# A change to a kernel

A Trainium2 kernel in Tile. Each change is traced through the code before it is run; then its result is given, and at the end why.

## The inputs

From the reference program:

~~~python
D_MODEL = 1024
BATCH = 1
SEQ = 1024
DEPTH = 1
N_HEADS_MLA = 8
QK_NOPE_DIM = 64
QK_ROPE_DIM = 32
V_HEAD_DIM = 64
Q_LORA_RANK = 384
KV_LORA_RANK = 256
D_MLA = N_HEADS_MLA * V_HEAD_DIM
N_CONV_GROUPS = 4
CONV_GROUP_DIM = 64
D_CONV = N_CONV_GROUPS * CONV_GROUP_DIM
CONV_WIDTH = 3
N_FOURIER_GROUPS = 4
FOURIER_GROUP_DIM = 64
D_FOURIER = N_FOURIER_GROUPS * FOURIER_GROUP_DIM
D_MIX = D_MLA + D_CONV + D_FOURIER
IN_SPLITS = (Q_LORA_RANK, KV_LORA_RANK, QK_ROPE_DIM, D_CONV, D_CONV, D_CONV, D_FOURIER)
D_IN = sum(IN_SPLITS)
N_EXPERT_GROUPS = 4
EXPERTS_PER_GROUP = 8
TOP_K_IN_GROUP = 2
D_EXPERT = 256
Q_BLOCK = 128
ROPE_THETA = 10000.0
LN_EPS = 1e-5
RMS_EPS = 1e-6
DEEPNORM_ALPHA = (2.0 * DEPTH) ** 0.25
DEEPNORM_BETA = (8.0 * DEPTH) ** -0.25
kernel_name = 'hybrid_mla_conv_fourier_hmoe_deepnorm_encoder'
_drawn_inputs = setup_inputs
def setup_inputs(seed: int = 0) -> dict:
    key = jax.random.key(seed)
    ks = jax.random.split(key, 24)
    f32 = jnp.float32
    L = DEPTH
    def nrm(k, shape, scale):
        return jax.random.normal(k, shape, f32) * scale
    return {
        'x': nrm(ks[0], (BATCH, SEQ, D_MODEL), 1.0),
        'ln_in_g': 1.0 + nrm(ks[1], (D_MODEL,), 0.02),
        'ln_in_b': nrm(ks[2], (D_MODEL,), 0.02),
        'w_in': nrm(ks[3], (L, D_MODEL, D_IN), D_MODEL ** -0.5),
        'g_q': 1.0 + nrm(ks[4], (L, Q_LORA_RANK), 0.02),
        'g_kv': 1.0 + nrm(ks[5], (L, KV_LORA_RANK), 0.02),
        'w_uq': nrm(ks[6], (L, Q_LORA_RANK, N_HEADS_MLA, QK_NOPE_DIM + QK_ROPE_DIM), Q_LORA_RANK ** -0.5),
        'w_ukv': nrm(ks[7], (L, KV_LORA_RANK, N_HEADS_MLA, QK_NOPE_DIM + V_HEAD_DIM), KV_LORA_RANK ** -0.5),
        'w_conv': nrm(ks[8], (L, CONV_WIDTH, D_CONV), CONV_WIDTH ** -0.5),
        'w_out': nrm(ks[9], (L, D_MIX, D_MODEL), DEEPNORM_BETA * D_MIX ** -0.5),
        'ln1_g': 1.0 + nrm(ks[10], (L, D_MODEL), 0.02),
        'ln1_b': nrm(ks[11], (L, D_MODEL), 0.02),
        'w_group': nrm(ks[12], (L, D_MODEL, N_EXPERT_GROUPS), D_MODEL ** -0.5),
        'b_group': nrm(ks[13], (L, N_EXPERT_GROUPS), 0.01),
        'w_router': nrm(ks[14], (L, D_MODEL, N_EXPERT_GROUPS, EXPERTS_PER_GROUP), D_MODEL ** -0.5),
        'b_router': nrm(ks[15], (L, N_EXPERT_GROUPS, EXPERTS_PER_GROUP), 0.01),
        'w_gate': nrm(ks[16], (L, N_EXPERT_GROUPS, EXPERTS_PER_GROUP, D_MODEL, D_EXPERT), D_MODEL ** -0.5),
        'w_up': nrm(ks[17], (L, N_EXPERT_GROUPS, EXPERTS_PER_GROUP, D_MODEL, D_EXPERT), D_MODEL ** -0.5),
        'w_down': nrm(ks[18], (L, N_EXPERT_GROUPS, EXPERTS_PER_GROUP, D_EXPERT, D_MODEL), DEEPNORM_BETA * D_EXPERT ** -0.5),
        'ln2_g': 1.0 + nrm(ks[19], (L, D_MODEL), 0.02),
        'ln2_b': nrm(ks[20], (L, D_MODEL), 0.02),
    }
def setup_inputs(seed=0):
    import zlib
    import numpy as np
    out = dict(_drawn_inputs(seed))
    spreads = {}
    factors = {'g_q': 8.0,
     'g_kv': 8.0,
     'b_group': 23.43,
     'b_router': 23.319,
     'ln2_g': 8.057,
     'ln2_b': 8.361}
    for name, (base, spread) in spreads.items():
        noise = np.random.default_rng([zlib.crc32(name.encode()), seed]).standard_normal(out[name].shape)
        drawn = base * np.exp(spread * noise) if base else spread * noise
        out[name] = jnp.asarray(drawn.astype(out[name].dtype))
    for name, factor in factors.items():
        out[name] = (out[name] * factor).astype(out[name].dtype)
    return out
~~~

## The kernel

This version passes the check below. Parts that the changes do not touch are left out, as marked.

~~~python
import numpy as np
from concourse import bass, mybir
F32 = mybir.dt.float32
F32R = mybir.dt.float32r
BF16 = mybir.dt.bfloat16
I32 = mybir.dt.int32
U32 = mybir.dt.uint32
AF = mybir.ActivationFunctionType
ALU = mybir.AluOpType
AX = mybir.AxisListType
PSUM = bass.MemoryType.PSUM
DRAM = bass.MemoryType.DRAM
P = 128
NTOK = 1024
D = 1024
NT = NTOK // P
KD = D // P
H = 8
QR = 384
KVR = 256
NE = 32
BLK = P
NOV = 15
EMPTY = 4096.0
ALPHA = 2.0 ** 0.25
SCALE = 96 ** -0.5
LN_EPS = 1e-5
RMS_EPS = 1e-6
RF = 4
NF = NTOK // RF
LEAD = 4
HOLD = 2
GA = 6
def constants():
# ... lines 35 to 39 left out
    c["ropec"] = np.ascontiguousarray(np.tile(np.concatenate([cos, cos], 0), (4, 1)).astype(np.float32))
    c["ropes"] = np.ascontiguousarray(np.tile(np.concatenate([-sin, sin], 0), (4, 1)).astype(np.float32))
    b = np.arange(NF).reshape(2, P)
    k2 = np.arange(NF)
    ft = np.zeros((RF, P, 2, 2, NF))
    for k1 in range(RF):
        for be in range(2):
            m = (b[be][:, None] * (k1 + RF * k2)[None, :]) % NTOK
            ph = 2 * np.pi * m / NTOK
            ft[k1, :, be, 0] = np.cos(ph)
            ft[k1, :, be, 1] = -np.sin(ph)
    c["ft"] = ft.astype(np.float32).reshape(RF, P, 4 * NF)
    i = np.arange(64)
    th = 2 * np.pi * ((i[:, None] * i[None, :]) % 64) / 64
# ... lines 54 to 69 left out
def layout(i):
# ... lines 71 to 73 left out
    bc = 672
    order = [w[:, 384:512], w[:, 512:640], w[:, 0:128], w[:, 128:256], w[:, 256:384], w[:, 1440:1568], w[:, 1568:1696]]
    for j in range(2):
        for s in (1, 2, 0):
            lo = bc + 256 * s + 128 * j
            order.append(w[:, lo:lo + 128])
    z["wt"] = np.stack([t.reshape(KD, P, P).transpose(1, 0, 2).reshape(P, KD * P) for t in order])
    wpe = np.concatenate([w[:, 640:672], w[:, 656:672], w[:, 640:656]], 1)
    z["wpe"] = wpe.reshape(KD, P, 64).transpose(1, 0, 2).reshape(P, KD * 64)
    def col(v):
        return v.reshape(-1, P).T
# ... lines 85 to 89 left out
    def wqt(cols):
        return cols.reshape(3, P, P).transpose(1, 0, 2).reshape(P, 3 * P)
    qt = [wqt(wq[:, 2 * hp:2 * hp + 2, :64].reshape(QR, P)) for hp in range(4)]
    qt += [wqt(wq[:, 4 * j:4 * j + 4, 64:].reshape(QR, P)) for j in range(2)]
    z["wq"] = np.stack(qt)
# ... lines 95 to 107 left out
def build(tc, nc, A, dbg=None, stop=None):
    import contextlib
    V, S, G, T = nc.vector, nc.scalar, nc.gpsimd, nc.tensor
    ctx = contextlib.ExitStack()
    cp = ctx.enter_context(tc.tile_pool(name="cp", bufs=1))
    tp = ctx.enter_context(tc.tile_pool(name="tp", bufs=1))
    sp = ctx.enter_context(tc.tile_pool(name="sp", bufs=2))
    dp = ctx.enter_context(tc.tile_pool(name="dp", bufs=1, space=DRAM))
    pp = ctx.enter_context(tc.tile_pool(name="pp", bufs=1, space=PSUM))
    SLOTS = {"W": 7, "H": 16, "L": 10, "O": 8, "M": 6}
    def dump(name, ap):
        if dbg and name in dbg:
            nc.sync.dma_start(A[name], ap)
    def f32(ap):
        return ap.bitcast(F32)
    def big(tag, name, dt=F32, shape=(P, 1024)):
        return tp.tile(list(shape), dt, name=name, tag=tag, bufs=SLOTS[tag])
    def acc(name="acc"):
        return pp.tile([P, 1024], F32, name=name, tag="acc", bufs=3)
    def sm(name="sm"):
        return pp.tile([P, 512], F32, name=name, tag="sm", bufs=2)
    def s2(name, shape=(P, 512)):
        return sp.tile(list(shape), F32, name=name, tag="s2", bufs=4)
    def qtile(name, dt=F32):
        return sp.tile([P, 512], dt, name=name, bufs=1)
    def split(src, hi, lo):
        S.activation(hi, src, AF.Copy)
        V.tensor_sub(lo, src, f32(hi))
    def mm3(out, lh, ll, rh, rl, start, stop):
        T.matmul(out, lh, rh, start=start, stop=False)
        T.matmul(out, lh, rl, start=False, stop=False)
        T.matmul(out, ll, rh, start=False, stop=stop)
    def half(i):
        return slice(512 * i, 512 * i + 512)
    def tok(t):
        return slice(t * P, (t + 1) * P)
    ident = cp.tile([P, P], F32, name="ident")
    nc.scalar.dma_start(ident, A["ident"])
    vec = cp.tile([P, 43], F32, name="vec")
# ... lines 147 to 150 left out
    eps = cp.tile([P, 2], F32, name="eps")
    V.memset(eps[:, 0:1], LN_EPS)
    V.memset(eps[:, 1:2], RMS_EPS)
    ones = cp.tile([P, P], F32, name="ones")
    V.memset(ones, 1.0)
    bd = big("L", "bd", F32, (P, 2 * P))
    negi = cp.tile([NT, NT], F32, name="negi")
    ah_d = dp.tile([NTOK, D], F32, name="ah_d")
    h1_d = dp.tile([NTOK, D], F32, name="h1_d")
    y_d = dp.tile([2 * NTOK, D], F32, name="y_d")
    def stats(src):
        st = sp.tile([P, 2, 6], F32, name="st", bufs=4)
        for j in range(2):
            V.bn_stats(st[:, j], src[:, half(j)])
        mv = sp.tile([P, 2], F32, name="mv", bufs=4)
        V.bn_aggr(mv, st)
        rs = sp.tile([P, 1], F32, name="rs", bufs=4)
        S.activation(rs, mv[:, 1:2], AF.Sqrt, bias=eps[:, 0:1])
        V.reciprocal(rs, rs)
        return mv[:, 0:1], rs
    hh = [big("H", f"hh{k}", F32R) for k in range(KD)]
# ... lines 172 to 174 left out
    def load_w(j):
        n = 512 if j == "pe" else 1024
        raw = big("W", "wr", F32, (P, n))
        nc.sync.dma_start(raw, A["wpe"] if j == "pe" else A["wt"][j])
        wts[j] = [raw, n]
    def split_w(j):
        raw, n = wts[j]
        wh, wl = big("W", "wh", F32R, (P, n)), big("W", "wl", F32R, (P, n))
        split(raw, wh, wl)
        wts[j] = (wh, wl)
# ... lines 185 to 197 left out
    def ln_tile(t):
        mu, rs = stats(xt[t])
        if t % 2 == 0:
            V.tensor_scalar(xt[t], xt[t], mu, rs, op0=ALU.subtract, op1=ALU.mult)
        else:
            nb = sp.tile([P, 1], F32, name="nb")
            V.tensor_scalar(nb, mu, rs, -1.0, op0=ALU.mult, op1=ALU.mult)
            S.activation(xt[t], xt[t], AF.Identity, bias=nb, scale=rs)
    def scaled_residual(t):
        al = big("M", "al")
        G.tensor_tensor(al, xt[t], ag, ALU.mult)
        G.tensor_tensor(al, al, ab, ALU.add)
        nc.sync.dma_start(ah_d[tok(t)], al)
    def transp(hf_, k):
        ps = sm("tr")
        for j in range(4):
            T.transpose(ps[:, tok(j)], xt[4 * hf_ + j][:, tok(k)], ident)
        h = s2("hf")
        S.activation(h, ps, AF.Identity, bias=lnb[:, k:k + 1], scale=lng[:, k:k + 1])
        V.tensor_copy(hh[k][:, half(hf_)], h)
        V.tensor_sub(hl[k][:, half(hf_)], h, f32(hh[k][:, half(hf_)]))
    IP = {}
    def inproj_half(j, i):
        wh, wl = wts[j]
        m = 64 if j == "pe" else P
        if j not in IP:
            IP[j] = acc("ip")
        for k in range(KD):
            mm3(IP[j][:m, half(i)], wh[:, k * m:(k + 1) * m], wl[:, k * m:(k + 1) * m], hh[k][:, half(i)],
                hl[k][:, half(i)], k == 0, k == KD - 1)
    def inproj(j):
        for i in range(2):
            inproj_half(j, i)
        return IP[j]
# ... lines 232 to 244 left out
    for k in range(KD):
        transp(1, k)
    S.activation(ag, ag, AF.Copy, scale=ALPHA)
    S.activation(ab, ab, AF.Copy, scale=ALPHA)
    for t in range(NT):
        scaled_residual(t)
# ... lines 251 to 253 left out
    load_w(1)
    oT = [None] * 8
    fu = []
    def fourier_in(ct, ps):
        fT = big("L", "fT")
        S.activation(fT, ps, AF.Copy)
        av = [big("L", "fa", F32, (P, 4, 256)) for _ in range(2)]
        for t in range(8):
            ps = sm("fc")
            T.matmul(ps[:, :256], fT[:, tok(t)], bd, start=True, stop=True)
            S.activation(av[t // 4][:, t % 4], ps[:, :256], AF.Copy)
        return av
    def butterfly(av):
        x02, x13 = (av[0][:, 0:2], av[1][:, 0:2]), (av[0][:, 2:4], av[1][:, 2:4])
        pm = [big("L", "fp", F32, (P, 2, 2, 256)) for _ in range(2)]
        p_, m_ = pm[0][:, 0], pm[0][:, 1]
        pp_, mm_ = pm[1][:, 0], pm[1][:, 1]
        G.tensor_tensor(p_, x02[0], x02[1], ALU.add)
        G.tensor_tensor(pp_, x13[0], x13[1], ALU.add)
        G.tensor_tensor(m_, x02[0], x02[1], ALU.subtract)
        G.tensor_tensor(mm_, x13[0], x13[1], ALU.subtract)
        u = [big("M", "fu", F32, (P, 2, 2, 256)) for _ in range(2)]
        us = [u[0][:, 0], u[0][:, 1], u[1][:, 0], u[1][:, 1]]
        G.tensor_tensor(us[0], p_, pp_, ALU.add)
        G.tensor_tensor(us[2], p_, pp_, ALU.subtract)
        G.tensor_tensor(us[1][:, :, 0:128], m_[:, :, 0:128], mm_[:, :, 128:256], ALU.subtract)
        G.tensor_tensor(us[1][:, :, 128:256], m_[:, :, 128:256], mm_[:, :, 0:128], ALU.add)
        G.tensor_tensor(us[3][:, :, 0:128], m_[:, :, 0:128], mm_[:, :, 128:256], ALU.add)
        G.tensor_tensor(us[3][:, :, 128:256], m_[:, :, 128:256], mm_[:, :, 0:128], ALU.subtract)
        fu.append(us)
    ft = {}
    def load_ft(k1):
        ft[k1] = big("W", "ftab", F32, (P, 2, 2, NF))
        nc.sync.dma_start(ft[k1].rearrange("p a b n -> p (a b n)"), A["ft"][k1])
    def fourier_out(k1):
        for ct in range(2):
            if oT[6 + ct] is None:
                oT[6 + ct] = big("O", "oF")
            ov = oT[6 + ct].rearrange("p (k r) -> p r k", r=RF)
            ps = sm("fy")
            n = 0
            for be in range(2):
                for ri in range(2):
                    T.matmul(ps[:, :NF], fu[ct][k1][:, be, 128 * ri:128 * ri + 128], ft[k1][:, be, ri], start=n == 0,
                             stop=n == 3)
                    n += 1
            S.activation(ov[:, k1], ps[:, :NF], AF.Copy)
    fa0 = fourier_in(0, IP[5])
    inproj_half(0, 0)
    fa1 = fourier_in(1, IP[6])
    inproj_half(0, 1)
    split_w(1)
    load_w(2)
    class Latent:
        def __init__(self, n):
            self.n, self.cf, self.sq = n, [], None
        def add(self, ps):
            c = big("O", "cf")
            V.tensor_copy(c, ps)
            s = big("O", "sq")
            S.activation(s, ps, AF.Square)
            if self.sq is not None:
                G.tensor_tensor(s, s, self.sq, ALU.add)
            self.sq = s
            self.cf.append(c)
        def norm(self):
            self.rst = big("O", "rst")
            for i in range(2):
                ps = sm("ms")
                T.matmul(ps, ones, self.sq[:, half(i)], start=True, stop=True)
                S.activation(self.rst[:, half(i)], ps, AF.Sqrt, bias=eps[:, 1:2], scale=1.0 / self.n)
                V.reciprocal(self.rst[:, half(i)], self.rst[:, half(i)])
        def done(self):
            out = []
            for c in self.cf:
                V.tensor_mul(c, c, self.rst)
                ch, cl = big("L", "ch", F32R), big("L", "cl", F32R)
                split(c, ch, cl)
                out.append((ch, cl))
            return out
# ... lines 334 to 355 left out
    ropek = [big("O", "ropek", F32, (32, 1024)) for _ in range(2)]
    nc.sync.dma_start(ropek[0], A["ropec"][0:32])
    nc.sync.dma_start(ropek[1], A["ropes"][0:32])
    inproj("pe")
    lq.norm()
# ... lines 361 to 363 left out
    V.tensor_add(kr, kr, k2)
    S.activation(kr, kr, AF.Copy, scale=SCALE)
    krs = big("O", "krs")
    krh, krl = krs[0:32], krs[32:64]
    S.activation(krh.bitcast(F32R), kr, AF.Copy)
    V.tensor_sub(krl, kr, krh)
    split_w(7)
# ... lines 371 to 373 left out
    cvs[0] = big("O", "cs")
    S.activation(cvs[0], IP[7], AF.Copy)
    cq = lq.done()
    split_w(8)
    load_w(9)
    def conv_mid(j, ps):
        up = big("O", "up")
        V.tensor_mul(up, ps, cvs[j])
        y = big("O", "oC")
        V.tensor_scalar(y, up, wconv[:, 3 * j + 1:3 * j + 2], None, op0=ALU.mult)
        V.scalar_tensor_tensor(y[:, 1:], up[:, :NTOK - 1], wconv[:, 3 * j:3 * j + 1], y[:, 1:], op0=ALU.mult, op1=ALU.add)
        V.scalar_tensor_tensor(y[:, :NTOK - 1], up[:, 1:], wconv[:, 3 * j + 2:3 * j + 3], y[:, :NTOK - 1],
                               op0=ALU.mult, op1=ALU.add)
        oT[4 + j] = y
    inproj(8)
    conv_mid(0, IP[8])
    split_w(9)
    load_w(10)
    inproj(9)
    V.tensor_mul(oT[4], IP[9], oT[4])
    split_w(10)
    load_w(11)
    inproj(10)
    cvs[1] = big("O", "cs")
    S.activation(cvs[1], IP[10], AF.Copy)
    split_w(11)
    load_w(12)
# ... lines 401 to 403 left out
    def load_kv(name, tag):
        raw = big("W", name + "r")
        nc.sync.dma_start(raw, A[name])
        rv = raw.rearrange("p (a k c) -> p a k c", k=2, c=P if name == "wk" else 512)
        for k in range(2):
            G.tensor_scalar(rv[:, :, k], rv[:, :, k], gkv[:, k:k + 1], 0.0, op0=ALU.mult, op1=ALU.add)
        h_, l_ = big(tag, name + "h", F32R), big(tag, name + "l", F32R)
        split(raw, h_, l_)
        return h_, l_
    wvh, wvl = load_kv("wv", "W")
    wkh, wkl = load_kv("wk", "M")
    inproj(12)
    V.tensor_mul(oT[5], IP[12], oT[5])
    for n, (ch, cl) in enumerate(ckv + cq):
        dump(f"cn{n}", f32(ch))
# ... lines 419 to 421 left out
    for s in range(2):
        d = {n: big("H", f"{n}{s}", F32R) for n in ("QO", "QOl", "KO", "KOl")}
        d.update(dE)
        sets.append(d)
    vv = [big("H", "v", F32, (P, 2, 512)) for _ in range(4)]
    def const_rows(d, e, zero, one, pe, eng=None):
        eng = eng or G
        for n in ("K" + e, "K" + e + "l", "Q" + e + "l"):
            eng.memset(f32(d[n][zero]), 0.0)
        eng.memset(f32(d["K" + e][one]), 1.0)
        V.tensor_copy(d["K" + e][pe], krh)
        V.tensor_copy(d["K" + e + "l"][pe], krl)
    def qw(j):
        raw = qtile("wqr")[:, :3 * P]
        nc.sync.dma_start(raw, A["wq"][j])
        for k in range(3):
            G.tensor_scalar(raw[:, tok(k)], raw[:, tok(k)], gq[:, k:k + 1], 0.0, op0=ALU.mult, op1=ALU.add)
        wh, wl = qtile("wqh", F32R)[:, :3 * P], qtile("wql", F32R)[:, :3 * P]
        split(raw, wh, wl)
        return wh, wl
    def qproj(w):
        ps = acc("qp")
        for i in range(2):
            for k in range(3):
                mm3(ps[:, half(i)], w[0][:, tok(k)], w[1][:, tok(k)], cq[k][0][:, half(i)], cq[k][1][:, half(i)],
                    k == 0, k == 2)
        return ps
    def qnope(hp, ps):
        d = sets[hp % 2]
        S.activation(d["QE"][0:64], ps[0:64], AF.Copy)
        V.tensor_sub(d["QEl"][0:64], ps[0:64], f32(d["QE"][0:64]))
        S.activation(d["QO"][64:128], ps[64:128], AF.Copy)
        V.tensor_sub(d["QOl"][64:128], ps[64:128], f32(d["QO"][64:128]))
    pes = []
    swap = [(i + 16) % 32 for i in range(32)]
    ropes = {}
    def qpe(ps):
        r1, r2 = big("W", "r1"), big("W", "r2")
        V.tensor_mul(r1, ps, ropes["c"])
        V.stream_shuffle(r2, ps, swap)
        V.tensor_mul(r2, r2, ropes["s"])
        G.tensor_tensor(r1, r1, r2, ALU.add)
        rh, rl = big("M", "rh", F32R), big("M", "rl", F32R)
        split(r1, rh, rl)
        pes.append((rh, rl))
    def place_pe(hp):
        d = sets[hp % 2]
        rh, rl = pes[hp // 2]
        b = 64 * (hp % 2)
        S.activation(d["QE"][64:96], f32(rh[b:b + 32]), AF.Copy)
        V.tensor_copy(d["QEl"][64:96], f32(rl[b:b + 32]))
        S.activation(d["QO"][0:32], f32(rh[b + 32:b + 64]), AF.Copy)
        V.tensor_copy(d["QOl"][0:32], f32(rl[b + 32:b + 64]))
    def kproj(hp):
        ps = acc("kp")
        for i in range(2):
            for k in range(2):
                ks = slice(hp * 256 + k * P, hp * 256 + (k + 1) * P)
                mm3(ps[:, half(i)], wkh[:, ks], wkl[:, ks], ckv[k][0][:, half(i)], ckv[k][1][:, half(i)], k == 0, k == 1)
        return ps
    def knope(hp, ps):
        d = sets[hp % 2]
        for n, r in (("KE", slice(0, 64)), ("KO", slice(64, 128))):
            S.activation(d[n][r], ps[r], AF.Copy, scale=SCALE)
            V.scalar_tensor_tensor(d[n + "l"][r], ps[r], SCALE, f32(d[n][r]), op0=ALU.mult, op1=ALU.subtract)
    def rows(h):
        if h % 2 == 0:
            return slice(0, 104), slice(96, 128), slice(96, 104)
        return slice(0, 128), slice(32, 64), slice(32, 40)
    def operands(h):
        d = sets[(h // 2) % 2]
        e = "E" if h % 2 == 0 else "O"
        return d["Q" + e], d["Q" + e + "l"], d["K" + e], d["K" + e + "l"]
    mxs = {}
    def max_tile(h, t):
        q, _, k, _ = operands(h)
        r, z, m = rows(h)
        if t == 0:
            G.memset(f32(q[z]), 0.0)
            mxs[h] = sp.tile([P, NT], F32, name="mx")
        ps = acc("mp")
        for i in range(2):
            T.matmul(ps[:, half(i)], q[r, tok(t)], k[r, half(i)], start=True, stop=True)
        V.tensor_reduce(mxs[h][:, t:t + 1], ps, AX.X, ALU.max)
    def max_rows(h):
        q = operands(h)[0]
        m = rows(h)[2]
        ps = sm("mt")
        T.transpose(ps[0:NT, 0:P], mxs[h], ident)
        V.tensor_tensor(q[m].rearrange("r (t j) -> r t j", t=NT),
                        negi[:, :, None].to_broadcast([NT, NT, P]),
                        ps[0:NT, None, 0:P].to_broadcast([NT, NT, P]), ALU.mult)
    def vproj(t):
        ps = sm("vp")
        for k in range(2):
            mm3(ps, ckv[k][0][:, tok(t)], ckv[k][1][:, tok(t)], wvh[:, half(k)], wvl[:, half(k)], k == 0, k == 1)
        S.activation(vv[t // 2][:, t % 2], ps, AF.Copy)
    pvs, prob, ssums = {}, {}, {}
    def score(h, t):
        q, ql, k, kl = operands(h)
        r = rows(h)[0]
        ps = acc("sc")
        for i in range(2):
            mm3(ps[:, half(i)], k[r, tok(t)], kl[r, tok(t)], q[r, half(i)], ql[r, half(i)], True, True)
        p = big("W", "p")
        S.activation(p, ps, AF.Exp)
        prob[h, t] = p
        if t == 1:
            ssums[h] = big("W", "ssum")
            G.tensor_tensor(ssums[h], prob[h, 0], p, ALU.add)
        elif t > 1:
            G.tensor_tensor(ssums[h], ssums[h], p, ALU.add)
    def pv(h, t):
        if t == 0:
            pvs[h] = sm("pv")
        p = prob.pop((h, t))
        for i in range(2):
            T.matmul(pvs[h][64 * i:64 * i + 64], vv[t // 2][:, t % 2, 64 * h:64 * h + 64], p[:, half(i)],
                     start=t == 0, stop=t == NT - 1)
    def finish(h):
        dn = sm("dn")
        for i in range(2):
            T.matmul(dn[64 * i:64 * i + 64], ones[:, 0:64], ssums[h][:, half(i)], start=True, stop=True)
        rec = s2("rec")
        V.reciprocal(rec, dn)
        if h % 2 == 0:
            oT[h // 2] = big("O", "oM")
        o = oT[h // 2][64 * (h % 2):64 * (h % 2) + 64]
        for i in range(2):
            hs = slice(64 * i, 64 * i + 64)
            V.tensor_mul(o[:, half(i)], pvs[h][hs], rec[hs])
    w0 = qw(0)
    w1 = qw(4)
    ropes["c"], ropes["s"] = big("W", "ropec"), big("W", "ropes")
    nc.sync.dma_start(ropes["c"], A["ropec"])
    nc.sync.dma_start(ropes["s"], A["ropes"])
    ps = qproj(w0)
    const_rows(sets[0], "E", slice(96, 128), slice(96, 104), slice(64, 96))
    qnope(0, ps)
    ps = kproj(0)
    knope(0, ps)
    ps = qproj(w1)
    qpe(ps)
    const_rows(sets[0], "O", slice(32, 64), slice(32, 40), slice(0, 32))
    w2 = qw(5)
    place_pe(0)
    for t in range(4):
        vproj(t)
    load_ft(0)
    load_ft(1)
    ps = qproj(w2)
    for t in range(4, 8):
        vproj(t)
    for t in range(4):
        max_tile(0, t)
    qpe(ps)
    for k1 in range(RF):
        if k1 >= 2:
            load_ft(k1)
        fourier_out(k1)
        max_tile(0, k1 + 4)
    const_rows(sets[1], "O", slice(32, 64), slice(32, 40), slice(0, 32))
    max_rows(0)
    woh, wol, wraw = [None] * KD, [None] * KD, [None] * KD
    def load_wo(m):
        wraw[m] = big("M", "wor")
        nc.sync.dma_start(wraw[m], A["wo"][m])
    def split_wo(m):
        woh[m], wol[m] = big("H", f"woh{m}", F32R), big("H", f"wol{m}", F32R)
        split(wraw[m], woh[m], wol[m])
    for h in range(H):
        if h == 6:
            for m in range(6):
                load_wo(m)
        nxt = h + 1
        odd = h % 2 == 1 and nxt < H
        hp = nxt // 2
        if odd:
            wn = qw(hp)
        for t in range(NT):
            score(h, t)
            if odd and t == 0:
                qnope(hp, qproj(wn))
            if odd and t == 1:
                knope(hp, kproj(hp))
                place_pe(hp)
            if nxt < H:
                lo = 3 if odd else 0
                for u in range(NT):
                    if min(6, lo + (u if not odd else u // 2)) == t:
                        max_tile(nxt, u)
                if t == 6:
                    max_rows(nxt)
            if t == 0 and h > 0:
                pv(h - 1, 6)
                pv(h - 1, 7)
            if t == 1 and h > 0:
                finish(h - 1)
            if t >= 2 and t % 2 == 0:
                pv(h, t - 2)
                pv(h, t - 1)
            if h == 6 and t in (3, 6):
                split_wo(t // 3 - 1)
            if h == 7 and t in (3, 6):
                split_wo(t // 3 + 1)
    pv(H - 1, 6)
    pv(H - 1, 7)
    finish(H - 1)
    for k in range(8):
        dump(f"oT{k}", oT[k])
    if stop == "1B":
        ctx.close()
        return
    for m in (6, 7):
        load_wo(m)
    g1, b1 = big("L", "g1"), big("L", "b1")
    nc.sync.dma_start(g1, A["rows"][2:3].to_broadcast([P, D]))
    nc.sync.dma_start(b1, A["rows"][3:4].to_broadcast([P, D]))
    io = cp.tile([P, 310], F32, name="io")
    nc.sync.dma_start(io, A["io"])
    iorow, tri = io[:, 0:128], io[:, 128:256]
    ids = io[:, 256:288].rearrange("p (j c t) -> p c j t", j=2, c=2)
    m128, n16 = io[:, 288:295], io[:, 295:310]
    kept_w = qtile("wql")
    wr = kept_w[:, :KD * 36].rearrange("p (k c) -> p k c", k=KD)
    nc.sync.dma_start(kept_w[:, :KD * 36], A["wr"])
    brt = cp.tile([P, 36], F32, name="brt")
    nc.sync.dma_start(brt, A["br"].to_broadcast([P, 36]))
    wcs = cp.tile([P, 36], F32, name="wcs")
    lg = cp.tile([P, NT, 40], F32, name="lg")
    V.memset(lg[:, :, 36:40], -3.0e38)
    oh, ol, al = {}, {}, {}
    def kept(shape, name, dt=F32):
        return cp.tile([P] + list(shape), dt, name=name)
    def view(v, **ns):
        ks = " ".join(ns)
        return v.rearrange(f"p ({ks}) -> p {ks}", **dict(list(ns.items())[1:]))
    def bc(ap, *shape):
        return ap.to_broadcast([P] + list(shape))
    OH = view(qtile("wqr"), c=2, t=NT, g=4, e=8)
    OHf = OH.rearrange("p c t g e -> p c t (g e)")
    cpre = qtile("wqh")
# ... lines 664 to 674 left out
    class Scratch:
        def __init__(self, name, n=1024):
            self.t, self.n, self.c = (big("W", name) if n > 512 else s2(name)), 0, n
        def __call__(self, *shape):
            n = int(np.prod(shape))
            v = self.t[:, self.n:self.n + n]
            self.n += n
            assert self.n <= self.c, (self.n, shape)
            return v if len(shape) == 1 else view(v, **{f"a{i}": k for i, k in enumerate(shape)})
    def router_constants():
        ps = sm("rb")
        wb = view(s2("wb")[:, :KD * 36], k=KD, c=36)
        V.tensor_tensor(wb, wr, l1b[:, :, None].to_broadcast([P, KD, 36]), ALU.mult)
        V.tensor_tensor(wr, wr, l1g[:, :, None].to_broadcast([P, KD, 36]), ALU.mult)
        red = s2("red")
        for n, w in enumerate((wb, wr)):
            V.tensor_reduce(red[:, 36 * n:36 * n + 36], w.rearrange("p k c -> p c k"), AX.X, ALU.add)
        T.matmul(ps[:, 0:72], ones, red[:, 0:72], start=True, stop=True)
        V.tensor_add(brt, ps[:, 0:36], brt)
        V.tensor_copy(wcs, ps[:, 36:72])
    def load_al(t):
        al[t] = big("M", "al2")
        nc.sync.dma_start(al[t], ah_d[tok(t)])
    def split_o(t):
        oh[t], ol[t] = big("W", "oh", F32R, (P, KD, P)), big("W", "ol", F32R, (P, KD, P))
        for m in (4, 5, 6, 7, 0, 1, 2, 3):
            S.activation(oh[t][:, m], oT[m][:, tok(t)], AF.Copy)
            V.tensor_sub(ol[t][:, m], oT[m][:, tok(t)], f32(oh[t][:, m]))
    def op_part(ps, t, m, i, first, last):
        mm3(ps[:, half(i)], oh[t][:, m], ol[t][:, m], woh[m][:, half(i)], wol[m][:, half(i)], first, last)
    class Token:
        def __init__(self, t):
            self.t = t
        def half(self, i):
            x = al[self.t]
            if i == 0:
                self.st = sp.tile([P, 2, 6], F32, name="st", bufs=4)
            V.tensor_add(x[:, half(i)], self.ps[i][:, half(i)], x[:, half(i)])
            V.bn_stats(self.st[:, i], x[:, half(i)])
        def norm(self):
            t, x = self.t, al[self.t]
            mv = sp.tile([P, 2], F32, name="mv", bufs=4)
            V.bn_aggr(mv, self.st)
            rs = self.rs = sp.tile([P, 1], F32, name="rs", bufs=4)
            S.activation(rs, mv[:, 1:2], AF.Sqrt, bias=eps[:, 0:1])
            V.reciprocal(rs, rs)
            nb = self.nb = sp.tile([P, 1], F32, name="nbm", bufs=4)
            V.tensor_scalar(nb, mv[:, 0:1], rs, -1.0, op0=ALU.mult, op1=ALU.mult)
            h1 = big("M", "h1")
            cut = 640 if t == NT - 1 else D
            for e, c in ((G, slice(0, cut)), (V, slice(cut, D))):
                if c.start < D:
# ... lines 727 to 731 left out
        def transpose(self, qs=(0, 1)):
            if qs[0] == 0:
                self.xT = big("W", "xT", F32, (P, KD, P))
            for q in qs:
                ps = sm("xtr")
                for k in range(4):
                    T.transpose(ps[:, tok(k)], al[self.t][:, tok(4 * q + k)], ident)
                S.activation(self.xT[:, 4 * q:4 * q + 4], view(ps, k=4, c=P), AF.Copy)
        def logits(self):
            ps = self.lg = sm("lg")[:, :36]
            for k in range(KD):
                T.matmul(ps, self.xT[:, k], wr[:, k], start=k == 0, stop=k == KD - 1)
        def choose(self):
# ... lines 745 to 761 left out
            if t == 0:
                V.tensor_copy(pre[:, 0], C[:, 0])
            else:
                V.tensor_tensor(pre[:, t], pre[:, t - 1], C[:, t], ALU.add)
        def place(self):
            t, s = self.t, self.s
            ps = sm("pos")[:, :NE]
            T.matmul(ps, ltb, C[:, t], start=True, stop=t == 0)
            if t > 0:
# ... lines 771 to 778 left out
        def table(self):
            ps = sm("tab")[:, :2 * NE]
            for c in range(2):
                T.matmul(ps, self.so[:, c], self.tv[:, c].rearrange("p j e -> p (j e)"), start=c == 0, stop=c == 1)
            if self.t == 0:
                V.tensor_copy(tabs, ps)
            elif self.t < NT - 1:
                V.tensor_tensor(tabs, ps, tabs, ALU.add)
            else:
                self.last = V.scalar_tensor_tensor(idx.rearrange("p j e -> p (j e)"), ps, EMPTY, tabs, op0=ALU.add, op1=ALU.add)
    def keep_scale(out, ix):
        V.tensor_tensor(out, ix[:, 1], ix[:, 0], ALU.subtract)
        V.tensor_scalar(out, out, -ALPHA / NTOK, ALPHA, op0=ALU.mult, op1=ALU.add)
    def combine_weights():
# ... lines 793 to 795 left out
        V.tensor_tensor(ex[:, :, 4], top[:, 1, :, 1], top[:, 1, :, 0], ALU.subtract)
        S.activation(ex, ex, AF.Exp)
        V.tensor_reduce(gs, ex[:, :, 0:4], AX.X, ALU.add)
        V.tensor_scalar(m1, ex[:, :, 4], 1.0, None, op0=ALU.add)
        V.tensor_tensor(m1, m1, gs, ALU.mult)
        V.reciprocal(wts_[:, 0], m1)
        V.tensor_tensor(wts_[:, 1], wts_[:, 0], ex[:, :, 4], ALU.mult)
        tv = view(s2("tv"), c=2, t=NT, e=NE)
        V.tensor_tensor(tv, OHf, bc(wts_[:, :, :, None], 2, NT, NE), ALU.mult)
        slot_sum(Scratch("cs")(8, P), ptok, lambda c, t: tv[:, c, t], NE, cw)
        keep_scale(cz, idx)
    def slot_rows(so, key, c):
        for t in range(NT):
            V.tensor_scalar(so[:, t], iorow, key[:, c, t:t + 1], None, op0=ALU.is_equal)
    def slot_mm(ps, so, val, c):
        for t in range(NT):
            T.matmul(ps, so[:, t], val(c, t), start=c + t == 0, stop=c + t == NT)
    def slot_sum(so, key, val, n, out):
        ps = sm("tab")[:, :n]
        for c in range(2):
            slot_rows(so, key, c)
            slot_mm(ps, so, val, c)
        V.tensor_copy(out, ps)
    STAGES = [[(Token.transpose, 2), (Token.logits, 6), (Token.choose, 6), (Token.place, 11), (Token.table, 14)],
# ... lines 820 to 842 left out
    for t in range(NT):
        d = max(part[t, i][-1] for i in range(2))
        for i in range(2):
            hooks.setdefault(part[t, i][-1] if t == NT - 1 else d, []).append((Token.half, t, i))
        hooks.setdefault(d, []).append((Token.norm, t))
        if t < NT - 1:
            for f, o in STAGES[t == NT - 2]:
                hooks.setdefault(d + o, []).append((f, t))
    load_al(1)
    with tc.manual_schedule(engines={mybir.EngineType.PE}):
        for n, (t, m, i) in enumerate(seq):
            if n == min(part[t, i][0] for i in range(2)):
                ps = acc("op")
                tk[t].ps = [ps, acc("op") if t == NT - 1 else ps]
                if t + 2 < NT:
                    load_al(t + 2)
# ... lines 859 to 872 left out
    if stop == "1C":
        ctx.close()
        return
    def overflow_counts():
        s, s3 = Scratch("ro"), Scratch("rx")
        q7, cnt = s(NE, 7), s(NE)
        ps = sm("cnt")
        T.matmul(ps[:, :NE], oneb, pre[:, NT - 1], start=True, stop=True)
        V.tensor_copy(cnt, ps[:, :NE])
# ... lines 882 to 886 left out
        V.tensor_copy(ovn, sa[:, 16:])
        cur, nxt = sa, sb
        for sh in (1, 2, 4, 8, 16):
            V.tensor_tensor(nxt[:, 16:], cur[:, 16:], cur[:, 16 - sh:16 - sh + NE], ALU.add)
            cur, nxt = nxt, cur
        end = cur[:, 16:]
        V.tensor_scalar(nov, end[:, NE - 1:NE], 1.0, None, op0=ALU.max)
# ... lines 894 to 896 left out
        V.tensor_reduce(ove_f, ovx, AX.X, ALU.add)
        V.tensor_scalar(ove, ove_f, float(NE - 1), None, op0=ALU.min)
        tmp, obt, qq, qd = s(2, NT, NE), s(2, NT), s3(2, NT, 7), s3(2, NT)
        V.tensor_tensor(tmp, OHf, bc(ovn[:, None, None, :], 2, NT, NE), ALU.mult)
# ... lines 901 to 905 left out
        V.tensor_scalar(qd, qd, 0.5, None, op0=ALU.is_gt)
        V.tensor_tensor(obt, obt, qd, ALU.mult)
        return obt
    def overflow_table(obt):
# ... lines 910 to 919 left out
        for c in range(2):
            ps = sm("tab")[:, :3 * NOV]
            for t in range(NT):
                T.matmul(ps, so[:, t], tv[:, c, t].rearrange("p j e -> p (j e)"), start=t == 0, stop=t == NT - 1)
            if c == 0:
# ... lines 925 to 927 left out
                yield
            else:
                V.tensor_tensor(tab.rearrange("p j e -> p (j e)"), ps, half_.rearrange("p j e -> p (j e)"), ALU.add)
        V.tensor_scalar(idxo, tab[:, 0:2], EMPTY, None, op0=ALU.add)
# ... lines 932 to 934 left out
    WTAGS = ["L"] * 8 + ["H"] * 16
    SPLITS = (0, 1, 2, 3, 4, 5)
    OVB = 4
    POOLLO = (1, 4)
    wcount = [0]
    def wtile(name):
        n = wcount[0]
        wcount[0] += 1
        return big(WTAGS[n % len(WTAGS)], name)
    EW, xe, scat = {}, {}, []
    def load_e(b, src, hold=6):
        EW[b] = [wtile("we") for _ in range(6)]
        fetch(b, src, hold)
    def fetch(b, src, hold=6):
        for j in range(6):
            n, o = ("wgu", 1024 * j) if j < 4 else ("wd", 1024 * (j - 4))
            with tc.issue_after(tk[NT - 1].stored.ins) if j >= hold else contextlib.nullcontext():
                nc.sync.dma_start(EW[b][j], src(n, slice(o, o + 1024)))
    def static_src(e):
        return lambda n, s: A[n][e][:, s]
    def dynamic_src(e):
        return lambda n, s: A[n][bass.ds(e, 1), :, s].rearrange("o p c -> p (o c)")
    def gather(b, g, idx):
        G.indirect_dma_start(out=g, out_offset=None, in_=h1_d, in_offset=bass.IndirectOffsetOnAxis(ap=idx, axis=0),
                             bounds_check=NTOK - 1, oob_is_err=False)
    ES = {}
    def split_e(b, j):
        if j not in SPLITS:
            ES[b, j] = EW[b][j], None
            return
        wh, wl = (big("W" if j == 4 else "O", n, F32R) for n in ("eh", "el"))
        S.activation(wh, EW[b][j], AF.Copy)
        (G if j in POOLLO else V).tensor_tensor(wl, EW[b][j], f32(wh), ALU.subtract)
        ES[b, j] = wh, wl
    def xtrans(b, g):
        xh, xl = big("W", "xe", F32R), big("W", "xe", F32R)
        for q in range(2):
            ps = sm("xtr")
            for k in range(4):
                T.transpose(ps[:, tok(k)], g[:, tok(4 * q + k)], ident)
            S.activation(xh[:, half(q)], ps, AF.Copy)
            V.tensor_sub(xl[:, half(q)], ps, f32(xh[:, half(q)]))
        xe[b] = xh, xl
    def emm(out, x, w, ks, cs, start, stop):
        mm3(out, x[0][:, ks], x[1][:, ks], w[0][:, cs], w[1][:, cs], start, stop)
    def gate_up(b):
        ps = acc("gu")
        for k in range(KD):
            emm(ps[:, 0:512], xe[b], ES[b, k // 2], tok(k), half(k % 2), k == 0, k == KD - 1)
        return ps
    def hidden(ps, w):
        sh = s2("sh")
        S.activation(sh[:, 0:256], ps[:, 0:256], AF.Silu)
        V.scalar_tensor_tensor(sh[:, 256:512], ps[:, 256:512], w, sh[:, 0:256], op0=ALU.mult, op1=ALU.mult)
        return sh[:, 256:512]
    HT = {}
    def htrans(b, hd):
        ps = sm("htr")
        for k in range(2):
            T.transpose(ps[:, tok(k)], hd[:, tok(k)], ident)
        hT = sp.tile([P, 512], F32R, name="hT", tag="s2", bufs=4)
        S.activation(hT[:, :256], ps[:, :256], AF.Copy)
        V.tensor_sub(hT[:, 256:], ps[:, :256], f32(hT[:, :256]))
        HT[b] = hT
    def down(b, g, z, idx):
        hT = HT.pop(b)
        ps = acc("dn")
        for i in range(2):
            for k in range(2):
                emm(ps[:, half(i)], (hT[:, 0:256], hT[:, 256:512]), ES[b, 4 + k], tok(k), half(i), k == 0, k == 1)
        y = big("M", "ye")
        V.scalar_tensor_tensor(y, g, z, ps, op0=ALU.mult, op1=ALU.add)
        return G.indirect_dma_start(out=y_d, out_offset=bass.IndirectOffsetOnAxis(ap=idx, axis=0), in_=y, in_offset=None,
                                    bounds_check=2 * NTOK - 1, oob_is_err=False)
    def column(t, b):
        return t[:, b:b + 1]
    NS = NE + 1
    stat = [(column(ig, b), column(isc, b), column(cw, b), column(cz, b)) for b in range(NE)]
    stat.append((idxo[:, 0, 0:1], idxo[:, 1, 0:1], column(cwo, 0), column(czo, 0)))
    gx = [big("M" if i < 4 else "L", f"gx{i}") for i in range(GA)]
    for i in range(GA):
        S.activation(gx[i], eps[:, 0:1].to_broadcast([P, D]), AF.Copy, scale=0.0)
    for b in range(NE):
        load_e(b, static_src(b), HOLD if b == 3 else 6)
    for b in range(GA):
        gather(b, gx[b], stat[b][0])
    with tc.issue_after(tk[NT - 1].last.ins):
        combine_weights()
    with tc.manual_schedule(engines={mybir.EngineType.PE}):
        xtrans(0, gx[0])
        for j in range(4):
# ... lines 1026 to 1061 left out
    with tc.For_i(1, n_ov, 1) as i:
# ... lines 1063 to 1065 left out
        ci, cf = sp.tile([P, 2], I32, name="ci"), sp.tile([P, 2], F32, name="cf")
# ... lines 1067 to 1078 left out
    for t in range(NT):
# ... lines 1080 to 1082 left out
        sc = sp.tile([P, 4], F32, name="sc", bufs=4)
        V.scalar_tensor_tensor(r, y0, 1.0, y1, op0=ALU.mult, op1=ALU.add, accum_out=sc[:, 0:1])
        V.tensor_scalar(sc[:, 1:2], sc[:, 0:1], -1.0 / D, None, op0=ALU.mult)
        junk = acc("junk")
        S.activation(junk, r, AF.Square, bias=sc[:, 1:2], accum_out=sc[:, 2:3])
# ... lines 1088 to 1093 left out
def kernel(**inputs):
# ... lines 1095 to 1100 left out
    for name, a in arrays.items():
        aps[name] = nc.dram_tensor(name, a.shape, mybir.dt.from_np(a.dtype), kind="ExternalInput").ap()
    aps["out"] = nc.dram_tensor("out", (NTOK, D), F32, kind="ExternalOutput").ap()
# ... lines 1104 to 1108 left out
~~~

## The check

Each version is built for the chip and then run in the instruction-level simulator with its race detector on. The run must end, and the outputs must be finite and agree with the reference within bounds. A version can fail by a data race, a semaphore race, a deadlock, NaN or inf, wrong values, a read of memory that it has not written, or a refusal by the build. The simulator fills memory that was never written with NaN and refuses most reads of bytes that still belong to an earlier tile. Tile gives a tile its slot at its first write; tiles of one tag take their slots in the order in which the code first writes them, while other ready work may be reordered; a deadlock over slots is found when the kernel is built.

## Change 1, to the kernel above

~~~diff
--- before.py
+++ after.py
@@ -285,19 +285,18 @@
     def load_ft(k1):
         ft[k1] = big("W", "ftab", F32, (P, 2, 2, NF))
         nc.sync.dma_start(ft[k1].rearrange("p a b n -> p (a b n)"), A["ft"][k1])
-    def fourier_out(k1):
-        for ct in range(2):
-            if oT[6 + ct] is None:
-                oT[6 + ct] = big("O", "oF")
-            ov = oT[6 + ct].rearrange("p (k r) -> p r k", r=RF)
-            ps = sm("fy")
-            n = 0
-            for be in range(2):
-                for ri in range(2):
-                    T.matmul(ps[:, :NF], fu[ct][k1][:, be, 128 * ri:128 * ri + 128], ft[k1][:, be, ri], start=n == 0,
-                             stop=n == 3)
-                    n += 1
-            S.activation(ov[:, k1], ps[:, :NF], AF.Copy)
+    def fourier_out(k1, ct):
+        if oT[6 + ct] is None:
+            oT[6 + ct] = big("O", "oF")
+        ov = oT[6 + ct].rearrange("p (k r) -> p r k", r=RF)
+        ps = sm("fy")
+        n = 0
+        for be in range(2):
+            for ri in range(2):
+                T.matmul(ps[:, :NF], fu[ct][k1][:, be, 128 * ri:128 * ri + 128], ft[k1][:, be, ri], start=n == 0,
+                         stop=n == 3)
+                n += 1
+        S.activation(ov[:, k1], ps[:, :NF], AF.Copy)
     fa0 = fourier_in(0, IP[5])
     inproj_half(0, 0)
     fa1 = fourier_in(1, IP[6])
@@ -542,46 +541,46 @@
         dn = sm("dn")
         for i in range(2):
             T.matmul(dn[64 * i:64 * i + 64], ones[:, 0:64], ssums[h][:, half(i)], start=True, stop=True)
-        rec = s2("rec")
-        V.reciprocal(rec, dn)
+        num, rec = s2("num"), s2("rec")
+        S.activation(num, pvs[h], AF.Copy)
+        S.activation(rec, dn, AF.Copy)
+        for i in range(2):
+            V.reciprocal(rec[:, 256 * i:256 * i + 256], rec[:, 256 * i:256 * i + 256])
         if h % 2 == 0:
             oT[h // 2] = big("O", "oM")
         o = oT[h // 2][64 * (h % 2):64 * (h % 2) + 64]
         for i in range(2):
             hs = slice(64 * i, 64 * i + 64)
-            V.tensor_mul(o[:, half(i)], pvs[h][hs], rec[hs])
-    w0 = qw(0)
+            V.tensor_mul(o[:, half(i)], num[hs], rec[hs])
     w1 = qw(4)
     ropes["c"], ropes["s"] = big("W", "ropec"), big("W", "ropes")
     nc.sync.dma_start(ropes["c"], A["ropec"])
     nc.sync.dma_start(ropes["s"], A["ropes"])
-    ps = qproj(w0)
+    order = contextlib.ExitStack()
+    order.enter_context(tc.manual_schedule(engines={mybir.EngineType.PE}))
+    qpe(qproj(w1))
+    w0 = qw(0)
     const_rows(sets[0], "E", slice(96, 128), slice(96, 104), slice(64, 96))
-    qnope(0, ps)
-    ps = kproj(0)
-    knope(0, ps)
-    ps = qproj(w1)
-    qpe(ps)
+    knope(0, kproj(0))
+    qnope(0, qproj(w0))
     const_rows(sets[0], "O", slice(32, 64), slice(32, 40), slice(0, 32))
+    place_pe(0)
     w2 = qw(5)
-    place_pe(0)
-    for t in range(4):
-        vproj(t)
     load_ft(0)
     load_ft(1)
-    ps = qproj(w2)
-    for t in range(4, 8):
+    for t in range(6):
         vproj(t)
-    for t in range(4):
-        max_tile(0, t)
-    qpe(ps)
     for k1 in range(RF):
         if k1 >= 2:
             load_ft(k1)
-        fourier_out(k1)
-        max_tile(0, k1 + 4)
+        for ct in range(2):
+            max_tile(0, 2 * k1 + ct)
+            fourier_out(k1, ct)
     const_rows(sets[1], "O", slice(32, 64), slice(32, 40), slice(0, 32))
+    for t in range(6, 8):
+        vproj(t)
     max_rows(0)
+    qpe(qproj(w2))
     woh, wol, wraw = [None] * KD, [None] * KD, [None] * KD
     def load_wo(m):
         wraw[m] = big("M", "wor")
@@ -589,37 +588,38 @@
     def split_wo(m):
         woh[m], wol[m] = big("H", f"woh{m}", F32R), big("H", f"wol{m}", F32R)
         split(wraw[m], woh[m], wol[m])
+    MAXES = [{0: (0,), 1: (1,), 2: (2,), 3: (3, 4), 4: (5,), 5: (6, 7)}, {3: (0, 1), 4: (2, 3), 5: (4, 5), 6: (6, 7)}]
+    wn = None
     for h in range(H):
         if h == 6:
             for m in range(6):
                 load_wo(m)
         nxt = h + 1
         odd = h % 2 == 1 and nxt < H
-        hp = nxt // 2
-        if odd:
-            wn = qw(hp)
+        early = h % 2 == 0 and nxt < H - 1
         for t in range(NT):
             score(h, t)
             if odd and t == 0:
-                qnope(hp, qproj(wn))
-            if odd and t == 1:
-                knope(hp, kproj(hp))
-                place_pe(hp)
+                knope(nxt // 2, kproj(nxt // 2))
+                place_pe(nxt // 2)
             if nxt < H:
-                lo = 3 if odd else 0
-                for u in range(NT):
-                    if min(6, lo + (u if not odd else u // 2)) == t:
-                        max_tile(nxt, u)
-                if t == 6:
-                    max_rows(nxt)
-            if t == 0 and h > 0:
-                pv(h - 1, 6)
-                pv(h - 1, 7)
-            if t == 1 and h > 0:
+                for u in MAXES[h % 2].get(t, ()):
+                    max_tile(nxt, u)
+            if h % 2 == 1 and t < 2:
+                pv(h - 1, 6 + t)
+            if h > 0 and t == 2:
                 finish(h - 1)
-            if t >= 2 and t % 2 == 0:
+            if t >= 2:
                 pv(h, t - 2)
-                pv(h, t - 1)
+            if nxt < H and t == 6 + h % 2:
+                max_rows(nxt)
+            if early and t == 4:
+                wn = qw(nxt // 2 + 1)
+            if early and t == 7:
+                qnope(nxt // 2 + 1, qproj(wn))
+            if odd and t == 7:
+                pv(h, 6)
+                pv(h, 7)
             if h == 6 and t in (3, 6):
                 split_wo(t // 3 - 1)
             if h == 7 and t in (3, 6):
@@ -627,6 +627,7 @@
     pv(H - 1, 6)
     pv(H - 1, 7)
     finish(H - 1)
+    order.close()
     for k in range(8):
         dump(f"oT{k}", oT[k])
     if stop == "1B":
~~~

### Trace

1. The hunks, in diff order.
   - `fourier_out(k1, ct)`: the loop over `ct` moves to the caller. It touches tags `sm` ("fy") and `O` ("oF"), `fu[ct][k1]` and `ft[k1]`.
   - `finish`: copies `pvs[h]` and `dn` from PSUM into `num` and `rec` (tag `s2`, 4 slots), takes two reciprocals in place, and multiplies from SBUF.
   - Prologue: a manual schedule for PE opens before `qpe(qproj(w1))`. `qw(4)` now precedes `qw(0)`. `vproj` is split 6 + 2. `max_tile(0, ·)` alternates with `fourier_out`, the max going first. `qpe(qproj(w2))` moves to the end.
   - Head loop: a `MAXES` table, `qnope` of the next pair one head earlier, and new places for `pv`, `finish` and `max_rows`.
   - `order.close()` after the last `finish`.

2. `finish`. `num` reads `pvs[h]` and `rec` reads `dn`, both [128, 512] F32 written in full: `pv` fills partitions 0-63 and 64-127, and `dn` likewise. The reciprocal slices 0:256 and 256:512 cover `rec`. In `V.tensor_mul(o[:, half(i)], num[hs], rec[hs])` both SBUF inputs start at partition 64·i, the same quadrant. Operands are legal, and each byte has a writer.

3. `pv` coverage. Every head runs `pv(h, t - 2)` for t = 2..7, giving tiles 0..5. Even heads get 6 and 7 at t = 0, 1 of the next head. Heads 1, 3, 5 get them at their own t = 7, and head 7 after the loop. `finish(h - 1)` at t = 2 comes after all of these and before `pv(h, 0)`. `pvs[h-1]` and `dn` take both `sm` slots; `pv(h, 0)` takes one after the ACT copies. No later PE write is needed to free it, so this closes.

4. Does early `qnope` overwrite live data? `d.update(dE)` gives both sets the same E tiles. At h = 0, t = 7, `qnope(1, ·)` writes `QE[0:64]` after `score(0, 7)` and writes `sets[1]` QO. At h = 2 it writes `sets[0]` QO, whose last reader is head 1; at h = 4 it writes `sets[1]`, last read by head 3. Tile's access tracking orders each write behind those reads. `knope` and `place_pe` at t = 0 of odd heads precede `max_tile(nxt, 0)` at t = 3. `MAXES` lists 0..7 once in both rows. Closed.

5. The single-buffer `qw` tiles run w1, w0, w2, wn. `qproj(w1)` precedes `qw(0)`, `qproj(w0)` precedes `qw(5)`, and `qproj(w2)` precedes the first `wn` at h = 0, t = 4. Each release comes from an earlier PE instruction, so this closes.

6. Tag `W`, 7 slots. `wvh`, `wvl`, `ropec`, `ropes` are held, leaving three. `r1`, `r2` of the first `qpe` use two, and `ftab` 0 the third. `ftab` 1 needs one of `r1`, `r2` or an earlier tile back. `wvh` and `wvl` now stay until `vproj(7)`, after the Fourier block, so they no longer help. `r1` and `r2` go free only after `split(r1, rh, rl)`, which needs `rh` and `rl`. Can those be written?

7. Tag `M`, 6 slots by `"M": 6`. Count what is live when the first `rh` is written:
   - `u = [big("M", "fu", ...) for _ in range(2)]`, once for each `fu` entry; `fourier_out` reads `fu[0]` and `fu[1]`, so 4 tiles;
   - `wvh, wvl = load_kv("wv", "W")` takes no M slot, but `load_kv("wk", "M")` takes 2, `wkh` and `wkl`, read by `kproj` up to `kproj(3)` at h = 5.

   The sum is 4 + 2 = 6. `rh, rl = big("M", "rh", F32R), big("M", "rl", F32R)` are tiles 7 and 8. The calls to `butterfly` are left out, but its allocation is printed and both entries must exist before `fourier_out`.

8. Which readers free an M slot? `us` places `us[0]`, `us[1]` in `u[0]` and `us[2]`, `us[3]` in `u[1]`. The last read of `fu[0]`'s `u[0]` is therefore `fourier_out(1, 0)`, and of `fu[1]`'s it is `fourier_out(1, 1)`. The `u[1]` tiles wait for k1 = 3. So `rh` needs at least `fourier_out(1, 0)` done, and `rl` needs `fourier_out(1, 1)`.

9. What must PE execute before that? Under `tc.manual_schedule(engines={mybir.EngineType.PE})` the PE stream is taken in written order:
   - `qproj(w1)`, `kproj(0)`, `qproj(w0)`, `vproj(0..5)`;
   - `max_tile(0, 0)`, `fourier_out(0, 0)`, `max_tile(0, 1)`, `fourier_out(0, 1)`;
   - `max_tile(0, 2)`, `fourier_out(1, 0)`, `max_tile(0, 3)`, `fourier_out(1, 1)`.

   `max_tile(0, 0)` multiplies `q[r, tok(t)]` with `r = slice(0, 104)`, which includes rows 64-95 of `QE`. Their writer is `place_pe(0)`: `S.activation(d["QE"][64:96], f32(rh[b:b + 32]), AF.Copy)`. Hence `max_tile(0, 0)` waits for `rh`, `rh` waits for an M slot, and the slot waits for `fourier_out(1, 0)`, which sits behind `max_tile(0, 0)` on PE.

10. Is there an escape? The eight `al` tiles end with their DMA to `ah_d` and are earlier than `fu`, so they hold nothing extra. `wkh`/`wkl` cannot leave before head 5. `rh` belongs to no other tag. Reordering the ACT, DVE and Pool work changes no link of the cycle. In the former code PE was not pinned: `fourier_out(0)` and `fourier_out(1)` used `sm` and depended on no `max_tile`, so they could run ahead and free both `u[0]` tiles. `vproj(0..7)` preceded them and freed `wvh`, `wvl` for `ftab` 1. That accounts for why 6 slots sufficed. The pin together with "max first" removes the way out.

11. The reading of `manual_schedule` as written order rests on its name and its use around hand-ordered PE sequences such as `seq`. If PE were free to reorder, step 9 would relax. Step 6 gives a second tie in the same direction: with `rh` blocked, `ftab` 1 has no W slot while `vproj(6)` and `vproj(7)` stand behind the Fourier block.

12. Weighing. Arithmetic, operand rules, row coverage and the head loop hold. The one fault is a slot cycle on tag `M`, met in the prologue before any score and present on every schedule that respects the pinned PE order. It should be found while the kernel is built, as a deadlock, before any value is computed. The forecast is a deadlock.

Verdict before the run: it deadlocks (chance of passing: 7 in 100).

### Result

The version deadlocked.

~~~text
DeadlockException: Deadlock detected!
Tile g1_2993 (needed by I-2995, InstDMACopy from kernel.py::639) is waiting for a slot of tag 'L' of pool 'tp' (bufs=10); all of that tag's slots are held by ch_1027, ch_1032, ch_1037, ch_823, ch_828, cl_1028, cl_1033, cl_1038, cl_824, cl_829.
Tile rh_1402 (needed by I-1404, InstActivation from kernel.py::134) is waiting for a slot of tag 'M' of pool 'tp' (bufs=6); all of that tag's slots are held by fu_672, fu_673, fu_760, fu_761, wkh_1292, wkl_1293.
Tile ftab_1576 (needed by I-1577, InstDMACopy from kernel.py::287) is waiting for a slot of tag 'W' of pool 'tp' (bufs=7); all of that tag's slots are held by ftab_1480, ftab_1482, r1_1396, ropec_1371, ropes_1372, wvh_1284, wvl_1285.
Tile wqr_2101 (needed by I-2102, InstDMACopy from kernel.py::435) is waiting for a slot of tag 'wqr' (without tag= or offset=, a tile's tag is its name) of pool 'sp' (bufs=1); all of that tag's slots are held by wqr_1757.
Tile wqh_1762 (needed by I-1764, InstActivation from kernel.py::134) is waiting for a slot of tag 'wqh' (without tag= or offset=, a tile's tag is its name) of pool 'sp' (bufs=1); all of that tag's slots are held by wqh_1476.
If the tiles on a line above must be live at the same time, raise bufs= for their tag or give some of them another tag.
  line 1105, in kernel: with tile.TileContext(nc, schedule_with_timeline_sim=True) as tc:
~~~

## Trying a fix

Steps 7 to 9 found this cycle. The M line confirms it: `rh_1402` waits while four `fu` tiles, `wkh_1292` and `wkl_1293` hold all six slots. Pinned `max_tile(0, 0)` must follow `fourier_out(1, 1)`, which releases the second slot.

~~~diff
--- before.py
+++ after.py
@@ -575,5 +575,7 @@
             load_ft(k1)
         for ct in range(2):
-            max_tile(0, 2 * k1 + ct)
+            if k1 >= 2:
+                for u in range(2):
+                    max_tile(0, 4 * k1 + 2 * ct - 8 + u)
             fourier_out(k1, ct)
     const_rows(sets[1], "O", slice(32, 64), slice(32, 40), slice(0, 32))
~~~

The first four `fourier_out` calls now need no `rh`; they release both `u[0]` tiles, which supply `rh` and `rl`. The W line already shows two `ftab` tiles placed, so the calls can run. Tiles 0 to 7 are each computed once, two before each later Fourier call. M then holds `wkh`, `wkl` and two `rh`/`rl` pairs, exactly six. The remaining risk is a head-loop slot cycle that the prologue hid; the counts for W, `sm` and H appear to close. Chance of passing: 84 in 100.

The patched version passed the check.

The pass confirms that the reordered prologue builds and computes right values, though the patched version was not run on a chip. It cures the fault, giving up the alternation of `max_tile` with the first four `fourier_out` calls. The try's "must follow `fourier_out(1, 1)`" is too strict. `max_tile(0, 0)` reads `QE` and not `QEl`, so it needs `rh` and not `rl`, and by the code `fourier_out(1, 0)` already returns the slot that `rh` can take. Even that order is needed only while `rh` stays in tag M with six slots. An order with `max_tile(0, 0)` right after `fourier_out(1, 0)` was not tested here.

## Why change 1 failed

The rule, from the setup's account of Tile: a tile takes its slot at its first write, and waits while all slots of its tag are held. At least one of those slots must therefore be freed by work that does not itself wait for that tile.

The passing kernel asked for the same `big("M", "rh", F32R)`, but PE was not pinned there. The Fourier matmuls need nothing that `rh` feeds, so they could go ahead of the waiting `max_tile` and free their inputs.

On a chip. The build stops while the instructions are being ordered, so no program exists and nothing reaches a chip.

The trace in hindsight. The forecast was right, by the real cause. Steps 7 to 9 decided it, and they hold.

Step 6 is false in "`r1` and `r2` go free only after `split(r1, rh, rl)`". The last read of `r2` is `G.tensor_tensor(r1, r1, r2, ALU.add)`, before `split`; only `r1` waits. Step 10 repeats the slip in "freed `wvh`, `wvl` for `ftab` 1": in the former code too, the slot of `r2` comes back without `rh` and can serve `ftab` 1.

Step 11 is false in "`ftab` 1 has no W slot". Two Fourier tables already hold W slots in the message; the one that is stuck is the third. It waits on `rh` as well, through `r1` or through the Fourier matmuls behind `max_tile(0, 0)`. The patched version passed with `vproj(6)` and `vproj(7)` still behind the Fourier block, so their place was no fault.

Step 5 is false in "Each release comes from an earlier PE instruction" for tag `wqr`: PE never reads the raw tile, and its last reader is the `V.tensor_sub` in `split`. The matmuls release only `wqh` and `wql`.

Step 7 rested on left-out `butterfly` calls, and step 11 on a guess about `manual_schedule`. The message bears out the count of four `fu` tiles, and both the halt and the pass agree with written PE order.

To carry over. When a change pins PE to written order and interleaves two chains, list the holders of each full tag at the first write of a tile one chain needs, and check that at least one slot is freed by work that is not behind a matmul that needs that tile.
